# A change to a kernel

A Trainium2 kernel in Tile for eight cores. Each change is traced through the code before it is run; then its result is given, and at the end why.

## The inputs

From the reference program:

~~~python
D_MODEL = 2048
BATCH = 1
SEQ = 512
DEPTH = 1
GRID_W = 64
CTX_LEN = 256
EPS = 1e-6
N_MOD = 6
M_HEADS = 4
M_HEAD_DIM = 256
M_WIDTH = M_HEADS * M_HEAD_DIM
M_CHUNK = 64
M_GATES = 4 * M_HEADS
M_COLS = 4 * M_WIDTH + M_GATES
CV_WIDTH = D_MODEL - M_WIDTH
CV_KSIZE = 31
CV_COLS = 2 * CV_WIDTH
D_MIX = M_WIDTH + CV_WIDTH
N_COLS = M_COLS + CV_COLS
PEER_HEADS = 8
PEER_NKEYS = 128
PEER_EXPERTS = PEER_NKEYS * PEER_NKEYS
PEER_QDIM = 256
PEER_HALF = PEER_QDIM // 2
PEER_TOPK = 16
PEER_BLOCK = 128
kernel_name = 'hybrid_mlstm_conformer_peer_dit'
_drawn_inputs = setup_float32
def setup_float32(seed: int = 0) -> dict:
    key = jax.random.key(0)
    ks = jax.random.split(key, 24)
    D = D_MODEL
    def nrm(k, shape, s):
        return jax.random.normal(k, shape, jnp.float32) * s
    gate_base = jnp.concatenate([jnp.zeros((M_HEADS,), jnp.float32), jnp.linspace(3.0, 6.0, M_HEADS, dtype=jnp.float32),
                                 jnp.zeros((M_HEADS,), jnp.float32), jnp.linspace(3.0, 6.0, M_HEADS, dtype=jnp.float32)])
    return {
        'x': nrm(ks[0], (BATCH, SEQ, D), 1.0),
        'c': nrm(ks[1], (BATCH, D), 1.0),
        'ctx': nrm(ks[2], (BATCH, CTX_LEN, D), 1.0),
        'c_ctx': nrm(ks[3], (D,), 1.0),
        'w_mod': nrm(ks[4], (DEPTH, D, N_MOD * D), 0.5 * D ** -0.5),
        'b_mod': nrm(ks[5], (DEPTH, N_MOD * D), 0.02),
        'g_mix': 1.0 + nrm(ks[6], (DEPTH, D), 0.02),
        'g_ffn': 1.0 + nrm(ks[7], (DEPTH, D), 0.02),
        'w_in': nrm(ks[8], (DEPTH, D, N_COLS), D ** -0.5),
        'b_gate': gate_base + nrm(ks[9], (DEPTH, M_GATES), 0.1),
        'g_mhn': 1.0 + nrm(ks[10], (DEPTH, M_WIDTH), 0.02),
        'conv_w': nrm(ks[11], (DEPTH, CV_KSIZE, CV_WIDTH), CV_KSIZE ** -0.5),
        'conv_b': nrm(ks[12], (DEPTH, CV_WIDTH), 0.02),
        'cn_g': 1.0 + nrm(ks[13], (DEPTH, CV_WIDTH), 0.02),
        'cn_b': nrm(ks[14], (DEPTH, CV_WIDTH), 0.02),
        'w_out': nrm(ks[15], (DEPTH, D_MIX, D), D_MIX ** -0.5),
        'w_query': nrm(ks[16], (DEPTH, D, PEER_HEADS * PEER_QDIM), D ** -0.5),
        'sub_keys': nrm(ks[17], (DEPTH, 2, PEER_NKEYS, PEER_HALF), PEER_HALF ** -0.5),
        'u_emb': nrm(ks[18], (DEPTH, PEER_EXPERTS, D), D ** -0.5),
        'v_emb': nrm(ks[19], (DEPTH, PEER_EXPERTS, D), 1.0),
        'g_final': 1.0 + nrm(ks[20], (D,), 0.02),
    }
def setup_float32(seed=0):
    import zlib
    import numpy as np
    out = dict(_drawn_inputs(seed))
    spreads = {}
    factors = {'g_mix': 3.34,
     'g_mhn': 67.899,
     'conv_b': 4.159,
     'cn_g': 56.284,
     'cn_b': 60.404,
     'g_final': 23.435,
     'g_ffn': 11.752}
    for name, (base, spread) in spreads.items():
        noise = np.random.default_rng([zlib.crc32(name.encode()), seed]).standard_normal(out[name].shape)
        drawn = base * np.exp(spread * noise) if base else spread * noise
        out[name] = __import__('jax').numpy.asarray(drawn.astype(out[name].dtype))
    for name, factor in factors.items():
        out[name] = (out[name] * factor).astype(out[name].dtype)
    return out
def setup_inputs():
    return {k: jnp.asarray(v).astype(jnp.bfloat16) for k, v in setup_float32(0).items()}
~~~

## The kernel

This version passes the check below. Parts that the changes do not touch are left out, as marked.

~~~python
import ml_dtypes
import numpy as np
import concourse.bass as bass
import concourse.tile as tile
from concourse import mybir
from concourse.kernels.custom_comms.mesh import (
    tile_mesh_allgather_device,
    tile_mesh_alltoall_device,
    tile_mesh_einops_device,
)
BF = mybir.dt.bfloat16
F32 = mybir.dt.float32
U32 = mybir.dt.uint32
ACT = mybir.ActivationFunctionType
OP = mybir.AluOpType
GROUPS = [list(range(8))]
EPS = 1e-6
BIG = 1e30
POOL = 190 * 1024
ALL8 = ("core_a", "core_b", "hbm")
ET = mybir.EngineType
def input_shard_spec():
    return {
        "x": (None, None, ALL8),
        "ctx": (None, None, ALL8),
        "w_out": (None, None, ALL8),
        "w_query": (None, None, ALL8),
        "u_emb": (None, ALL8, None),
        "v_emb": (None, ALL8, None),
        "b_gate": (None, None),
    }
def tables():
    ident = np.eye(128, dtype=np.float32)
    iota = np.tile(np.arange(128, dtype=np.float32)[None, :], (128, 1))
# ... lines 35 to 44 left out
def kernel(tc: tile.TileContext, ins: dict, outs: list) -> None:
# ... lines 46 to 56 left out
    out = outs[0][0]
    def ag(o, i, pat, stream=None, **sizes):
        tile_mesh_allgather_device(tc, o, i, pat, sizes=sizes or None, replica_groups=GROUPS, stream=stream)
    def a2a(o, i, pat, stream=None, **sizes):
        tile_mesh_alltoall_device(tc, o, i, pat, sizes=sizes or None, replica_groups=GROUPS, stream=stream)
    from contextlib import ExitStack
    with ExitStack() as es:
        cp = es.enter_context(tc.sbuf_pool(name="cp", bufs=1))
        pp = es.enter_context(tc.psum_pool(name="pp", bufs=1))
        es.enter_context(tc.manual_schedule(engines={ET.PE, ET.DVE, ET.Activation, ET.SP}))
        dp = es.enter_context(tc.tile_pool(name="dp", bufs=1, space=bass.MemoryType.DRAM))
# ... lines 68 to 70 left out
        def alloc(n, top=False):
            cand = [h for h in holes if h[1] - h[0] >= n]
            assert cand, (n, holes, sorted((v[0], v[1], k) for k, v in placed.items() if v[1] > 700))
            h = cand[-1] if top else cand[0]
            holes.remove(h)
            off = h[1] - n if top else h[0]
            rest = (h[0], off) if top else (off + n, h[1])
            if rest[1] > rest[0]:
                holes.append(rest)
            holes.sort()
            return off
        def give(off, n):
            holes.append((off, off + n))
            holes.sort()
            out_ = []
            for a, b in holes:
                if out_ and out_[-1][1] == a:
                    out_[-1] = (out_[-1][0], b)
                else:
                    out_.append((a, b))
            holes[:] = out_
        def T(shape, dt, name, bufs=1, top=False, off=None):
            n = int(np.prod(shape[1:])) * size_of[dt]
            n = (n + 31) // 32 * 32
            if name not in placed:
                placed[name] = (alloc(n * bufs, top) if off is None else off, n * bufs, off is None)
            return cp.tile(shape, dt, name=name, tag=name, bufs=bufs, offset=placed[name][0])
        def free(*names):
            for x in names:
                off, n, own = placed.pop(x)
                if own:
                    give(off, n)
        def after(dma, *insts):
            for x in insts:
                tc.add_manual_dep(
                    dma.ins, x.ins.name,
                    mybir.DependencyInfo(mybir.DependencyClass.Sync, mybir.DependencyReason.SCHED_ONLY),
                    reason="keep the queues free for the exchange",
                )
        def mm(shape=(128, 512), name="mm"):
            return pp.tile(list(shape), F32, name=name, tag="mm", bufs=3)
        def sm(shape=(128, 512), name="sm"):
            return pp.tile(list(shape), F32, name=name, tag="sm", bufs=3)
        def tpb(shape, name="tp"):
            return pp.tile(list(shape), BF, name=name, tag="tp", bufs=2)
        C_GFFN, C_GMHN, C_CB, C_CG, C_CBB, C_BM, C_CW = 0, 2, 4, 5, 6, 7, 15
# ... lines 117 to 119 left out
        def ldrow(t, r0, n, src, eng):
            return eng.dma_start(out=t[r0 : r0 + n, :], in_=src.rearrange("(a p) -> a p", p=128))
        def ld256(name, src):
            w = T([128, 16, 256], BF, name)
            return w, nc.sync.dma_start(out=w[:], in_=src)
        def ar(t):
            return t.rearrange("p (r a) c -> p a r c", a=2)
        def ld_in(name, c0, n):
            w = T([128, 16, n], BF, name)
            return w, nc.sync.dma_start(out=w[:], in_=w_in[:, :, bass.ds(c0, n)])
        def mod_cols(j):
            return w_mod[:, :, bass.ds(pid * 256 + j * 2048, 256)]
# ... lines 132 to 139 left out
        w_sc1, _ = ld256("wm1", mod_cols(1))
# ... lines 141 to 149 left out
        colsD = T([128, 20], F32, "colsD")
        cols = T([128, 46], F32, "cols")
        scol = T([128, 16, 2], F32, "scol")
        SH = T([128, 16, 4], BF, "SH")
# ... lines 154 to 165 left out
        def ldwk(h):
            return nc.sync.dma_start(out=ar(wk[:])[:, h], in_=ar(w_in)[:, h, :, bass.ds(pid * 128 + 1024, 128)])
# ... lines 168 to 174 left out
        for a in range(2):
            ps = pp.tile([128, 768], BF, name="xps", tag=("sm", "tp")[a], bufs=(3, 2)[a])
# ... lines 177 to 182 left out
        sg = T([128, 32], F32, "sg")
        nc.scalar.activation(sg[:], colsC[:, 0:32], ACT.Sigmoid)
        silf = T([128, 32], F32, "silf")
        nc.vector.tensor_mul(silf[:], sg[:], colsC[:, 0:32])
# ... lines 187 to 189 left out
        g_x0 = nc.vector.tensor_copy(xTo[:, 0, 0:256], xps[0][:, 0:256])
        ag(xT[:, 0:8, 0:256], xTo[:, 0, 0:256], "R p t -> S p R t", "x0")
        def mod_mm(w):
            ps = sm((128, 2, 4), "mod_ps")
            for a in range(2):
                for k in range(16):
                    nc.tensor.matmul(ps[:, a, :], w[:, k, a * 128 : a * 128 + 128], sil[:, :, k], start=(k == 0), stop=(k == 15))
            return ps
        def mod_own(w, bias, name, between=None):
            ps = mod_mm(w)
            if between:
                between()
            return mod_ev(ps, bias, name)
        def mod_ev(ps, bias, name):
            t = T([128, 2, 2], F32, "modt", bufs=2)
            o = T([128, 2, 2], F32, name)
            nc.vector.tensor_copy(t[:], ps[:, :, 2:4])
            nc.vector.tensor_add(o[:], ps[:, :, 0:2], t[:])
            last[0] = nc.vector.tensor_tensor(o[:], o[:], bias.unsqueeze(2).to_broadcast([128, 2, 2]), op=OP.add)
            return o
        last = [None]
        g_cd = []
        def cols_d():
            cps_d = tpb([128, 20], "colsD_ps")
            nc.tensor.transpose(cps_d[:], rowsD[:], ident[:20, :20])
            g_cd.append(nc.vector.tensor_copy(colsD[:], cps_d[:]))
        m_sc1 = mod_own(w_sc1, colsD[:, 18:20], "m_sc1", cols_d)
        scall = T([128, 8, 2, 2], F32, "scall")
        ag(scall[:], m_sc1[:], "R p c v -> S p R c v", "a")
        nc.vector.tensor_copy(xTo[:, 0, 256:768], xps[0][:, 256:768])
        ag(xT[:, 0:8, 256:768], xTo[:, 0, 256:768], "R p t -> S p R t", "x2")
        gmixb = colsD[:, 0:16].rearrange("p (r a) -> p r a", a=2).unsqueeze(3).to_broadcast([128, 8, 2, 2])
        sc4 = scol[:].rearrange("p (r a) v -> p r a v", a=2)
        nc.vector.tensor_scalar(sc4, scall[:], 1.0, None, op0=OP.add)
        have_sc = nc.vector.tensor_mul(sc4, sc4, gmixb)
        after(ldwk(1), g_cd[0])
        for tt in range(6):
            junk = T([128, 256], BF, "junk", bufs=2)
            sq = nc.scalar.activation(junk[:], xo[:, tt, :], ACT.Square, accum_out=ss[:, tt : tt + 1])
            if tt == 5:
                after(sq, last[0])
        ag(ssa[:], ss[:], "R p t -> S p R t", "s")
        g_x1 = nc.scalar.copy(xTo[:, 1, :], xps[1][:])
        ag(xT[:, 8:16, :], xTo[:, 1, :], "R p t -> S p R t", "x1")
        upad = T([128, 8, 94], BF, "upad")
        after(nc.gpsimd.memset(upad[:], 0.0), have_sc)
        bgc = T([128, 1], F32, "bgc")
        bgb = T([128, 1], BF, "bgb")
        after(nc.gpsimd.memset(bgb[:], 0.0), have_sc)
        GROW = (0, 64, 32, 96)
        wgz = T([128, 16, 128], BF, "wgz")
        after(nc.gpsimd.memset(wgz[:], 0.0), have_sc)
        selm = T([64, 2, 128], F32, "selm")
        after(nc.gpsimd.memset(selm[:], 0.0), have_sc)
        for d in range(2):
            after(nc.gpsimd.memset(selm[32 * d : 32 * d + 1, d, :], 1.0), have_sc)
        wg = T([128, 16, 16], BF, "wg")
        g_wg = nc.sync.dma_start(out=wg[:], in_=w_in[:, :, 4096:4112])
        after(g_wg, g_x1)
        wvg = T([128, 16, 132], BF, "wvg")
        nc.sync.dma_start(out=wvg[:, :, 0:128], in_=w_in[:, :, bass.ds(pid * 128 + 2048, 128)])
        placed["wm0"] = (alloc(8192, True), 8192, True)
        w_sh1, _ = ld256("wm0", mod_cols(0))
        wq, _ = ld_in("wq", head * 256, 256)
# ... lines 254 to 264 left out
        wca, _ = ld_in("wca", pid * 128 + 4112, 128)
        kps = [mm(), mm()]
        def sbc(k0, k1, v, n):
            return scol[:, k0:k1, v : v + 1].to_broadcast([128, k1 - k0, n])
        def xk(k):
            return xT[:, k % 2 * 8 + k // 2, :]
        def kscale(c):
            a, r4 = c // 2, slice(c % 2 * 4, c % 2 * 4 + 4)
            ts = []
            for v in (1, 0):
                t = T([128, 4, 128], F32, f"kt{v}", bufs=2)
                sc = ar(scol[:])[:, a, r4, v : v + 1].to_broadcast([128, 4, 128])
                nc.vector.tensor_tensor(t[:], ar(wk[:])[:, a, r4, :], sc, op=OP.mult)
                nc.scalar.copy(wkS[:, v, 0, 4 * c : 4 * c + 4, :], t[:])
                ts.append((v, t))
            for v, t in ts:
                nc.vector.tensor_tensor(wkS[:, v, 1, 4 * c : 4 * c + 4, :], t[:], wkS[:, v, 0, 4 * c : 4 * c + 4, :], op=OP.subtract)
        def kmm(c):
            for v in (1, 0):
                s0, n = (256, 512) if v == 0 else (0, 256)
                for k in range(4 * c, 4 * c + 4):
                    for i in range(2):
                        nc.tensor.matmul(kps[v][:, 0:n], wkS[:, v, i, k, :], xT[:, k, s0 : s0 + n], start=(k == 0 and i == 0), stop=(k == 15 and i == 1))
        def vscale(v, eng):
            after(eng.tensor_tensor(wvS[:, v, :, 0:128], wvg[:, :, 0:128], sbc(0, 16, v, 128), op=OP.mult), g_rt)
            gtmp = T([128, 16, 4], F32, "gtmp", bufs=2)
            eng.tensor_tensor(gtmp[:], wvg[:, :, 128:132], sbc(0, 16, v, 4), op=OP.mult)
            eng.tensor_copy(wvS[:, v, :, 128:132], gtmp[:])
            eng.tensor_tensor(wvS[:, v, :, 132:136], gtmp[:], wvS[:, v, :, 128:132], op=OP.subtract)
        def qscale(k0, k1):
            for k in range(k0, k1):
                nc.scalar.activation(wqS[:, 0, k, :], wq[:, k, :], ACT.Copy, scale=scol[:, k, 0:1])
                nc.vector.scalar_tensor_tensor(wqS[:, 1, k, :], wq[:, k, :], scol[:, k, 0:1], wqS[:, 0, k, :], op0=OP.mult, op1=OP.subtract)
        def hi_lo(src, n, name):
            hl = T([128, 2, n], BF, name)
            nc.vector.tensor_copy(hl[:, 0, :], src)
            nc.vector.tensor_tensor(hl[:, 1, :], src, hl[:, 0, :], op=OP.subtract)
            return hl
        def bcast_hl(dst_ps, hl, c):
            for i in range(2):
                nc.tensor.matmul(dst_ps, hl[:, i, c : c + 1].to_broadcast([128, 128]), ident[:], start=(i == 0), stop=(i == 1))
        kscale(0)
        kscale(1)
        kmm(0)
        nc.vector.tensor_reduce(rt[:], ssa[:].rearrange("p r t -> p t r"), axis=mybir.AxisListType.X, op=OP.add)
        nc.vector.tensor_scalar(rt[:], rt[:], 1.0 / 2048, EPS, op0=OP.mult, op1=OP.add)
        g_rt = nc.gpsimd.tensor_tensor(rt[:], rt[:], mhalf[:, 0:6], op=OP.pow)
        kscale(2)
        kmm(1)
        Rbc = T([128, 768], F32, "Rbc")
        rth = hi_lo(rt[:], 6, "rth")
        kscale(3)
        for b in range(2):
            rps = sm((128, 3, 128), "rps")
            for j in range(3):
                bcast_hl(rps[:, j, :], rth, b * 3 + j)
            nc.scalar.copy(Rbc[:, b * 384 : b * 384 + 384], rps[:].rearrange("p a b -> p (a b)"))
        kmm(2)
# ... lines 323 to 326 left out
        kmm(3)
        m_sh1 = mod_own(w_sh1, colsD[:, 16:18], "m_sh1")
        shall = T([128, 8, 2, 2], F32, "shall")
        ag(shall[:], m_sh1[:], "R p c v -> S p R c v", "a")
        SH5 = SH[:].rearrange("p (r a) v -> p r a v", a=2)
        nc.vector.tensor_copy(SH5[:, :, :, 0:2], shall[:])
        have_sh = nc.vector.tensor_sub(SH5[:, :, :, 2:4], shall[:], SH5[:, :, :, 0:2])
        vps = {}
        def vmm(b):
            ps = vps[b] = mm((128, 3, 136), "vps") if b else pp.tile([128, 3, 136], F32, name="vps", tag="tp", bufs=2)
            for j in range(3):
                tt = b * 3 + j
                for k in range(16):
                    nc.tensor.matmul(ps[:, j, :], xk(k)[:, tt * 128 : tt * 128 + 128], wvS[:, int(tt < 2), k, :], start=(k == 0), stop=(k == 15))
# ... lines 341 to 348 left out
        def bcast_rows(dst_ps, col):
            nc.tensor.matmul(dst_ps, col.to_broadcast([128, 128]), identf[:], start=True, stop=True)
        nc.vector.tensor_copy(Ro[:], Rbc[:, bass.ds(256 + half * 256, 256)])
        nc.vector.tensor_scalar(Rq[:], Ro[:], 1.0 / 16, None, op0=OP.mult)
        KT = T([128, 2, 2, 768], BF, "KT", top=True)
        QT = T([128, 2, 2, 256], BF, "QT", top=True)
        V = T([128, 6, 257], BF, "V", top=True)
        after(nc.gpsimd.memset(V[:, :, 256:257], 1.0), have_sc)
        so = T([128, 2, 256], F32, "so", top=True)
        acol = T([128, 6, 2], F32, "acol")
# ... lines 359 to 362 left out
        def bias_cols(w, ct, name):
            ps = sm((128, 4), "bps")
            for k in range(16):
                nc.tensor.matmul(ps[:], w[:, k, ct * 128 : ct * 128 + 128], SH[:, k, :], start=(k == 0), stop=(k == 15))
            b = T([128, 2], F32, name)
            tmp = T([128, 2], F32, "btmp", bufs=2)
            nc.vector.tensor_copy(tmp[:], ps[:, 2:4])
            nc.vector.tensor_add(b[:], ps[:, 0:2], tmp[:])
            return b
        def evac_hl(ps, n, R, bias, hi_dst, lo_dst):
            t = T([128, 512], F32, "evt", bufs=3, top=True)
            nc.vector.tensor_tensor(t[:, 0:n], ps, R, op=OP.mult)
            nc.scalar.activation(hi_dst, t[:, 0:n], ACT.Identity, bias=bias)
            nc.vector.scalar_tensor_tensor(lo_dst, t[:, 0:n], bias, hi_dst, op0=OP.add, op1=OP.subtract)
        after(d_wcb, have_sh)
        wo, d = ld_in("wo", head * 256 + 3072, 256)
        after(d, have_sh)
        woS = T([128, 16, 256], BF, "woS")
        w_late = {}
        w_late[2], _ = ld256("wm2", mod_cols(2))
        k_off = placed["wkS"][0]
        KTo = T([128, 2, 768], BF, "KTo", off=k_off + 0)
# ... lines 385 to 390 left out
        kd = dp.tile([8, 128, 2, 768], BF, name="kd", tag="kd")
        ag(kd[:], KTo[:], "R p a t -> S R p a t", "k")
        Bc = T([64, 768], F32, "Bc", off=k_off + 13824)
        after(nc.gpsimd.memset(Bc[:], 0.0), have_sh)
        cps_b = tpb([128, 46], "cols_ps")
        nc.tensor.transpose(cps_b[:], rowsB[:], ident[:46, :46])
        nc.vector.tensor_copy(cols[:], cps_b[:])
        for j in range(31):
            nc.gpsimd.tensor_scalar(diag[:, j, :], ident[:], cols[:, C_CW + j : C_CW + j + 1], None, op0=OP.mult)
        nc.gpsimd.tensor_tensor(woS[:], wo[:], sbc(0, 16, 0, 256), op=OP.mult)
        gt = T([128, 6, 128], F32, "gt")
        after(nc.gpsimd.memset(gt[:], 0.0), have_sh)
        irow = T([64, 768], F32, "irow", off=k_off + 4608)
        frow = T([64, 768], F32, "frow", off=k_off + 7680)
# ... lines 405 to 409 left out
        def qproj(ct):
            ps = mm()
            for i in range(32):
                nc.tensor.matmul(ps[:, 0:256], wqS[:, i % 2, i // 2, ct * 128 : ct * 128 + 128], xk(i // 2)[:, own], start=(i == 0), stop=(i == 31))
            qst.append(ps)
        def qevac(ct):
            ps = qst[ct]
            qb = bias_cols(wq, ct, f"qb{ct}")
            nc.vector.tensor_scalar(qb[:], qb[:], 1.0 / 16, None, op0=OP.mult)
            evac_hl(ps[:, 0:256], 256, Rq[:], qb[:, 0:1], QT[:, 0, ct, :], QT[:, 1, ct, :])
# ... lines 420 to 434 left out
        nc.vector.tensor_copy(bgc[:], bgb[:])
        nc.vector.tensor_scalar(gbc[:], gbc[:], bgc[:], None, op0=OP.add)
        vb_ps = sm((128, 2, 128), "vb_ps")
        for v in range(2):
            bcast_rows(vb_ps[:, v, :], vbc[:, v : v + 1])
# ... lines 440 to 442 left out
        for b in range(2):
            gr = sm((128, 3, 128), "grow")
            for j in range(3):
                nc.tensor.transpose(gr[:, j, :], gt[:, b * 3 + j, :], identf[:])
            grs.append(gr[:].rearrange("p a b -> p (a b)"))
        segs = ((0, 0, 256, 1), (0, 256, 384, 0), (1, 0, 384, 0))
        for b, c0, c1, v in segs:
            nc.scalar.activation(frow[:, b * 384 + c0 : b * 384 + c1], grs[b][64:128, c0:c1], ACT.Identity, bias=gbc[64:128, v : v + 1])
        nc.scalar.activation(lf[:], frow[:], ACT.Abs)
        nc.scalar.activation(lf[:], lf[:], ACT.Exp, scale=-1.0)
        for b, c0, c1, v in segs:
            nc.vector.tensor_scalar(irow[:, b * 384 + c0 : b * 384 + c1], grs[b][0:64, c0:c1], gbc[0:64, v : v + 1], None, op0=OP.add)
        for tt in range(6):
            v = 1 if tt < 2 else 0
            vin = nc.vector.scalar_tensor_tensor(Vo[:, tt, :], vps[tt // 3][:, tt % 3, 0:128], rt[:, tt : tt + 1], vb[:, v, :], op0=OP.mult, op1=OP.add)
        qevac(0)
        nc.scalar.activation(lf[:], lf[:], ACT.Ln, bias=1.0)
        for k in range(16):
            nc.vector.tensor_scalar(wcbS[:, k, :], wcb[:, k, :], scol[:, k, 0:1], None, op0=OP.mult)
        qproj(1)
        free("wm0")
        w_late[3], d = ld256("wm3", mod_cols(3))
        after(d, vin)
        nc.sync.dma_start(out=mask[:], in_=t_mask[bass.ds(half, 1), :, :].rearrange("o p (d j t) -> (o p) d j t", d=2, j=4))
        for r in range(2):
            dkt = nc.sync.dma_start(out=KT[:, :, r, :], in_=kd[bass.ds(head * 2 + r, 1), :, :, :].rearrange("o p a t -> (o p) a t"))
        vd = dp.tile([8, 128, 6, 128], BF, name="vd", tag="vd")
        ag(vd[:], Vo[:], "R p a e -> S R p a e", "k2")
        for r in range(2):
            dv = nc.sync.dma_start(out=V[:, :, r * 128 : r * 128 + 128], in_=vd[bass.ds(head * 2 + r, 1), :, :, :].rearrange("o p a e -> (o p) a e"))
        nc.vector.scalar_tensor_tensor(lf[:], frow[:], 0.0, lf[:], op0=OP.min, op1=OP.subtract)
        def scan(dst, src, o0, o1):
            nc.vector.tensor_tensor_scan(dst[0:1, :], src[0:1, :], src[0:1, :], 0.0, op0=o0, op1=o1)
            a, b = slice(0, 256), slice(256, 768)
            nc.vector.tensor_tensor_scan(
                dst[32:33, a][:, ::-1], src[32:33, a][:, ::-1], src[32:33, a][:, ::-1], 0.0, op0=o0, op1=o1
            )
            nc.vector.tensor_tensor_scan(
                dst[32:33, b][:, ::-1], src[32:33, b][:, ::-1], src[32:33, b][:, ::-1], dst[32:33, 0:1], op0=o0, op1=o1
            )
        scan(Bc, lf, OP.add, OP.bypass)
        nc.vector.tensor_sub(irow[:], irow[:], Bc[:])
        tabs = []
        for w, wS, nm in ((wcb, wcbS, "cb1"), (wca, wcaS, "cb0")):
            cb = bias_cols(w, 0, nm)
            ps = mm()
            for k in range(16):
                nc.tensor.matmul(ps[:], wS[:, k, :], xk(k)[:, 256:768], start=(k == 0), stop=(k == 15))
            t = T([128, 512], F32, "evt", bufs=3, top=True)
            nc.vector.tensor_tensor(t[:], ps[:], Rbc[:, 256:768], op=OP.mult)
            if nm == "cb1":
                nc.scalar.activation(t[:], t[:], ACT.Sigmoid, bias=cb[:, 0:1])
            tabs.append((t, cb))
        nc.vector.scalar_tensor_tensor(
            upad[:, :, 15:79], tabs[1][0][:].rearrange("p (a b) -> p a b", a=8), tabs[1][1][:, 0:1],
            tabs[0][0][:].rearrange("p (a b) -> p a b", a=8), op0=OP.add, op1=OP.mult,
        )
        m_ga1 = mod_own(w_late[2], cols[:, C_BM : C_BM + 2], "m_ga1")
        m_sh2 = mod_own(w_late[3], cols[:, C_BM + 2 : C_BM + 4], "m_sh2")
        free("wm2", "wm3")
        sh2a = T([128, 8, 2], F32, "sh2a")
        ag(sh2a[:], m_sh2[:, :, 0], "R p c -> S p R c", "a")
        scan(frow, irow, OP.max, OP.max)
        nc.vector.tensor_copy(Mo[:], frow[:, bass.ds(256 + half * 256, 256)])
        nc.vector.tensor_add(exo[:], Mo[:], Bc[:, bass.ds(256 + half * 256, 256)])
        cps = mm(name="cps")
        def taps(j0, j1):
            for j in range(j0, j1):
                nc.tensor.matmul(cps[:].rearrange("p (a b) -> p a b", a=8), diag[:, j, :], upad[:, :, j : j + 64], start=(j == 0), stop=(j == 30))
        taps(0, 18)
        acol_ps = sm((128, 6, 2), "acol_ps")
        for tt in range(6):
            nc.tensor.matmul(acol_ps[:, tt, :], irow[:, tt * 128 : tt * 128 + 128], selm[:, :, 0], start=True, stop=True)
        nc.vector.tensor_copy(acol[:], acol_ps[:])
        ecol_ps = sm((128, 2, 2), "ecol_ps")
        for t2 in range(2):
            nc.tensor.matmul(ecol_ps[:, t2, :], exo[:, t2 * 128 : t2 * 128 + 128], selm[:, :, 0], start=True, stop=True)
        Mb_ps = sm((128, 2, 256), "Mb_ps")
        for d in range(2):
            nc.tensor.matmul(Mb_ps[:, d, :], selm[:, d, :], Mo[:], start=True, stop=True)
        nc.vector.tensor_copy(Mb[:], Mb_ps[:])
        qevac(1)
        taps(18, 31)
        nc.scalar.activation(emx[:], ecol_ps[:], ACT.Exp, scale=-1.0)
        free("m_sh1", "wk", "wvg", "wg", "wgz", "KTo", "Vo", "gt", "frow", "lf", "Bc", "vb")
        free("irow", "Mo", "exo", "selm", "Rq", "Rbc", "wq", "wca", "wcb", "wkS", "wvS", "wqS", "wcaS", "wcbS")
# ... lines 529 to 531 left out
        for j in (4, 5):
            w_late[j], _ = ld256(f"wm{j}", mod_cols(j))
        skn = T([128, 2, 128], BF, "skn")
        nc.sync.dma_start(out=skn[:], in_=ins["sub_keys"][0].rearrange("q n d -> n q d"))
        mall = T([128, 8, 2, 256], BF, "mall")
        cvall = T([128, 8, 512], BF, "cvall")
        wout, _ = ld256("wout", ins["w_out"][0].rearrange("(k p) c -> p k c", p=128))
        u_e = ins["u_emb"][0]
        uts = []
        uns = []
        def fetch(gate=None):
            i = len(uns)
            if i < 16:
# ... lines 545 to 551 left out
                if gate:
                    after(d, gate)
                uns.append(un)
        def fill_pe(tag="tp"):
            i = len(uts)
            if i == 16:
                return None
            uT = T([128, 16, 128], BF, f"uT{i}", off=uT_off + i * 4096)
            pss = []
            for kk in range(2):
                ps = pp.tile([128, 8, 128], BF, name="tp", tag=tag, bufs=2 if tag == "tp" else 3)
                for k in range(8):
                    nc.tensor.transpose(ps[:, k, :], uns[i][:, (kk * 8 + k) * 128 : (kk * 8 + k + 1) * 128], ident[:])
                pss.append(ps)
            uts.append(uT)
            return uT, pss
        def fill_ev(f, act_only=False):
            if f is None:
                return
            uT, pss = f
            for kk in range(2):
                if kk == 0 and not act_only:
                    nc.vector.tensor_copy(uT[:, 0:8, :], pss[0][:])
                else:
                    nc.scalar.copy(uT[:, kk * 8 : kk * 8 + 8, :], pss[kk][:])
            if len(uts) > 10:
                fetch()
        def fill(n, act_only=False, tag="tp"):
            for _ in range(n):
                fill_ev(fill_pe(tag), act_only)
        def oproj(ct):
            ob = bias_cols(wo, ct, f"ob{ct}")
            ps = mm()
            for k in range(16):
                nc.tensor.matmul(ps[:, 0:256], woS[:, k, ct * 128 : ct * 128 + 128], xk(k)[:, own], start=(k == 0), stop=(k == 15))
            t = T([128, 512], F32, "evt", bufs=3, top=True)
            nc.vector.tensor_tensor(t[:, 0:256], ps[:, 0:256], Ro[:], op=OP.mult)
            nc.scalar.activation(so[:, ct, :], t[:, 0:256], ACT.Sigmoid, bias=ob[:, 0:1])
        W = T([128, 2, 6, 256], F32, "W", off=uT_off + 48 * 1024)
        Ssb = T([128, 6, 256], F32, "Ssb", off=uT_off + 42 * 1024)
        Pb = T([128, 2, 6, 256], BF, "Pb", off=uT_off + 36 * 1024)
        def wdve(st):
            for d in range(2):
                nc.vector.scalar_tensor_tensor(
                    W[:, d, st, :], Mb[:, d, :], acol[:, st, d : d + 1], mask[:, d, st - 2, :], op0=OP.subtract, op1=OP.max
                )
        def wact(st):
            for d in range(2):
                if st < 2:
                    nc.scalar.activation(W[:, d, st, :], Mb[:, d, :], ACT.Exp, scale=-1.0, bias=acol[:, st, d : d + 1])
                else:
                    nc.scalar.activation(W[:, d, st, :], W[:, d, st, :], ACT.Exp, scale=-1.0)
        for st in (2, 3, 4, 5):
            wdve(st)
        for st in (0, 1, 2, 3):
            wact(st)
        y = T([128, 2, 512], F32, "y", off=uT_off + 60 * 1024)
        cbias = cols[:, C_CB : C_CB + 1]
        nc.scalar.activation(y[:, 0, :], cps[:], ACT.Identity, bias=cbias)
        yb = T([128, 2, 512], BF, "yb")
        nc.scalar.activation(yb[:, 1, :], cps[:], ACT.Square, bias=cbias)
        nc.scalar.activation(yb[:, 0, :], cps[:], ACT.Identity, bias=cbias)
        def scores_qk(st):
            ps = mm()
            i = 0
            for a, b in ((0, 0), (1, 0), (0, 1)):
                for dt in range(2):
                    nc.tensor.matmul(ps[:, 0:256], KT[:, a, dt, st * 128 : st * 128 + 128], QT[:, b, dt, :], start=(i == 0), stop=(i == 5))
                    i += 1
            nc.vector.tensor_copy(Ssb[:, st, :], ps[:, 0:256])
        scores_qk(0)
        scores_qk(1)
        scores_qk(2)
        wact(4)
        wact(5)
        scores_qk(3)
        scores_qk(4)
        scores_qk(5)
        cst_ps = sm((128, 2, 4), "cst_ps")
        for j in range(2):
            for tt in range(4):
                nc.tensor.matmul(cst_ps[:, j, tt : tt + 1], yb[:, j, tt * 128 : tt * 128 + 128], ones_b[:], start=True, stop=True)
        csto = T([128, 8], F32, "csto")
        g_cs = nc.vector.tensor_copy(csto[:], cst_ps[:].rearrange("p a b -> p (a b)"))
        csta = T([128, 8, 8], F32, "csta")
        ag(csta[:], csto[:], "R p f -> S p R f", "c")
        for _ in range(6):
            fetch(g_cs)
        nps = {}
        dinv = T([128, 2, 2], F32, "dinv")
        hss = T([128, 2], F32, "hss")
        hfs = [T([128, 256], F32, f"hf{t2}") for t2 in range(2)]
        def rpow(x, eps, n):
            nc.gpsimd.tensor_scalar(x, x, eps, None, op0=OP.add)
            nc.gpsimd.tensor_tensor(x, x, mhalf[:, 0:n], op=OP.pow)
        def numer(d):
            for t2 in range(2):
                ps = nps[d, t2] = mm((128, 257), "nps")
                for st in range(6):
                    nc.tensor.matmul(ps[:], Pb[:, d, st, t2 * 128 : t2 * 128 + 128], V[:, st, :], start=(st == 0), stop=(st == 5))
        def numer_ev(d):
            for t2 in range(2):
                ps, di = nps[d, t2], dinv[:, d, t2 : t2 + 1]
                nc.vector.tensor_scalar(di, ps[:, 256:257], -1.0, emx[:, t2, d : d + 1], op0=OP.mult, op1=OP.max)
                nc.vector.tensor_tensor(di, ps[:, 256:257], di, op=OP.max)
                nc.vector.reciprocal(di, di)
                if d == 0:
                    nc.vector.tensor_scalar(hfs[t2][:], ps[:, 0:256], di, None, op0=OP.mult)
                else:
                    nc.vector.scalar_tensor_tensor(hfs[t2][:], ps[:, 0:256], di, hfs[t2][:], op0=OP.mult, op1=OP.add)
                    hj = T([128, 256], BF, "hj", bufs=2)
                    nc.scalar.activation(hj[:], hfs[t2][:], ACT.Square, accum_out=hss[:, t2 : t2 + 1])
                    rpow(hss[:, t2 : t2 + 1], 256 * EPS, 1)
        def pb(d):
            for st in range(6):
                nc.vector.tensor_mul(Pb[:, d, st, :], Ssb[:, st, :], W[:, d, st, :])
        pb(0)
        cst = T([128, 8], F32, "cst")
        g_cst = nc.vector.tensor_reduce(cst[:], csta[:].rearrange("p r f -> p f r"), axis=mybir.AxisListType.X, op=OP.add)
        nc.vector.tensor_scalar(cst[:], cst[:], 1.0 / 1024, None, op0=OP.mult)
        cmu = cst[:, 0:4]
        crs = T([128, 4], F32, "crs")
        nc.vector.tensor_mul(crs[:], cmu, cmu)
        nc.vector.tensor_sub(crs[:], cst[:, 4:8], crs[:])
        nc.vector.tensor_scalar(crs[:], crs[:], 0.0, EPS, op0=OP.max, op1=OP.add)
        nc.gpsimd.tensor_tensor(crs[:], crs[:], mhalf[:, 0:4], op=OP.pow)
        cmh = hi_lo(cmu, 4, "cmh")
        skT = T([128, 2, 128], BF, "skT")
        sk_ps = tpb([128, 2, 128], "sk_ps")
        for q in range(2):
            nc.tensor.transpose(sk_ps[:, q, :], skn[:, q, :], ident[:])
        nc.vector.tensor_copy(skT[:], sk_ps[:])
        oproj(0)
        numer(0)
        pb(1)
        m_sc2 = mod_own(w_late[4], cols[:, C_BM + 4 : C_BM + 6], "m_sc2")
        m_ga2 = mod_own(w_late[5], cols[:, C_BM + 6 : C_BM + 8], "m_ga2")
        free("wm4", "wm5")
        gs2 = T([128, 2], F32, "gs2")
        nc.vector.scalar_tensor_tensor(gs2[:], m_sc2[:, :, 0], 1.0, cols[:, C_GFFN : C_GFFN + 2], op0=OP.add, op1=OP.mult)
        nc.vector.tensor_scalar(gs2[:], gs2[:], 2048.0**0.5, None, op0=OP.mult)
        wq2, d = ld256("wq2", ins["w_query"][0].rearrange("(k p) c -> p k c", p=128))
        after(d, g_cs)
        crh = hi_lo(crs[:], 4, "crh")
        numer_ev(0)
        cb_ps = [sm((128, 4, 128), "cb_ps") for _ in range(2)]
        oproj(1)
        for hl, ps in zip((cmh, crh), cb_ps):
            for tt in range(4):
                bcast_hl(ps[:, tt, :], hl, tt)
        numer(1)
        nc.vector.tensor_tensor(y[:, 0, :], y[:, 0, :], cb_ps[0][:].rearrange("p a b -> p (a b)"), op=OP.subtract)
        nc.vector.tensor_tensor(y[:, 0, :], y[:, 0, :], cb_ps[1][:].rearrange("p a b -> p (a b)"), op=OP.mult)
        nc.scalar.activation(y[:, 1, :], y[:, 0, :], ACT.Sigmoid, scale=cols[:, C_CG : C_CG + 1], bias=cols[:, C_CBB : C_CBB + 1])
        numer_ev(1)
        nc.vector.tensor_scalar(y[:, 0, :], y[:, 0, :], cols[:, C_CG : C_CG + 1], cols[:, C_CBB : C_CBB + 1], op0=OP.mult, op1=OP.add)
        cvT = T([128, 512], BF, "cvT")
        g_cv = nc.vector.tensor_mul(cvT[:], y[:, 0, :], y[:, 1, :])
        placed.pop("xT")
        h2_off = placed.pop("wo")[0]
        placed.pop("woS")
        free("Ro", "evt")
        free("W", "Ssb", "Pb", "KT", "QT", "mask", "diag", "Mb", "upad")
        ag(cvall[:], cvT[:], "R p t -> S p R t", "c")
        f0 = fill_pe()
        fill_ev(f0, act_only=True)
        f1 = fill_pe("sm")
        hT_ps = pp.tile([128, 2, 256], BF, name="hT_ps", tag="mm", bufs=3)
        mT = T([128, 2, 256], BF, "mT")
        for t2 in range(2):
            hn = T([128, 256], BF, "hn", bufs=2)
            nc.vector.tensor_scalar(hn[:], hfs[t2][:], hss[:, t2 : t2 + 1], 16.0, op0=OP.mult, op1=OP.mult)
            for et in range(2):
                nc.tensor.transpose(hT_ps[:, et, t2 * 128 : t2 * 128 + 128], hn[:, et * 128 : et * 128 + 128], ident[:])
        for et in range(2):
            g_mt = nc.vector.scalar_tensor_tensor(
                mT[:, et, :], hT_ps[:, et, :], cols[:, C_GMHN + et : C_GMHN + et + 1], so[:, et, :], op0=OP.mult, op1=OP.mult
            )
        ag(mall[:], mT[:], "R p e t -> S p R e t", "m")
        for _ in range(4):
            fetch(g_mt)
        fill_ev(f1)
        free("dinv", "hss", "hf0", "hf1", "hj", "hn", "mT")
        free("V", "so")
        ops_ = [mm(name="x1_ps") for _ in range(2)]
        def oproj_mm(ct, k0, k1):
            for kt in range(k0, k1):
                rhs = cvall[:, kt, :] if kt < 8 else mall[:, (kt - 8) // 2 * 2 : (kt - 8) // 2 * 2 + 2, kt % 2, :]
                nc.tensor.matmul(ops_[ct][:], wout[:, (kt + 8) % 16, ct * 128 : ct * 128 + 128], rhs, start=(kt == 0), stop=(kt == 15))
        fill(1)
        fill(1, tag="sm")
        for ct in range(2):
            oproj_mm(ct, 0, 8)
        x1T = T([128, 2, 512], F32, "x1T")
        sq2_ps = sm((128, 2, 4), "sq2_ps")
        h2 = T([128, 2, 8, 512], BF, "h2", off=h2_off)
        sqs, x1gs = [], []
        for ct in range(2):
            oproj_mm(ct, 8, 16)
            nc.vector.scalar_tensor_tensor(x1T[:, ct, :], ops_[ct][:], m_ga1[:, ct, 0:1], xTo[:, ct, 256:768], op0=OP.mult, op1=OP.add)
            sq = T([128, 512], BF, "sq", bufs=2)
            x1g = T([128, 512], BF, "h2o", bufs=2)
            if ct:
                nc.scalar.activation(sq[:], x1T[:, ct, :], ACT.Square)
            g_x1 = nc.scalar.activation(x1g[:], x1T[:, ct, :], ACT.Copy, scale=gs2[:, ct : ct + 1])
            if not ct:
                nc.scalar.activation(sq[:], x1T[:, ct, :], ACT.Square)
                ag(h2[:, ct, :, :], x1g[:], "R p t -> S p R t", f"h{ct}")
            sqs.append(sq)
            x1gs.append(x1g)
        sh2h = hi_lo(sh2a[:].rearrange("p r c -> p (r c)"), 16, "sh2h")
        f5 = None
        for ct in range(2):
            for tt in range(4):
                nc.tensor.matmul(sq2_ps[:, ct, tt : tt + 1], sqs[ct][:, tt * 128 : tt * 128 + 128], ones_b[:], start=True, stop=True)
            if not ct:
                f5 = fill_pe()
        sqo = T([128, 8], F32, "sqo")
        nc.vector.tensor_copy(sqo[:], sq2_ps[:].rearrange("p a b -> p (a b)"))
        sqa = T([128, 16, 4], F32, "sqa")
        ag(sqa[:].rearrange("p (r c) t -> p r (c t)", r=8), sqo[:], "R p f -> S p R f", "h")
        ag(h2[:, 1, :, :], x1gs[1][:], "R p t -> S p R t", "h1")
        for _ in range(3):
            fetch(g_x1)
        qb_ps = sm((128, 2, 2), "qb_ps")
        for q in range(2):
            for k in range(16):
                nc.tensor.matmul(qb_ps[:, q, :], wq2[:, k, q * 128 : q * 128 + 128], sh2h[:, :, k], start=(k == 0), stop=(k == 15))
        fill_ev(f5)
        fill(1)
        free("yb", "y", "csto", "csta", "cst", "crs", "cvT", "xTo")
        ga2 = T([128, 256], F32, "ga2")
        x1o = T([128, 4, 256], F32, "x1o")
        x1t = T([128, 4, 256], F32, "x1t")
        gao = T([16, 256], F32, "gao")
        def x1_exchange():
            for tt in range(4):
                ps = sm((128, 256), "x1ps")
                for ct in range(2):
                    nc.tensor.transpose(ps[:, ct * 128 : ct * 128 + 128], x1T[:, ct, tt * 128 : tt * 128 + 128], identf[:])
                if tt < 3:
                    nc.scalar.copy(x1t[:, tt, :], ps[:])
            return ps
        def x1_exchange2(ps):
            nc.scalar.copy(x1t[:, 3, :], ps[:])
            ga_ps = sm((16, 2, 128), "ga_ps")
            for a in range(2):
                nc.tensor.matmul(ga_ps[:, a, :], m_ga2[:, a, 0:1].to_broadcast([128, 16]), identf[:], start=True, stop=True)
            nc.scalar.copy(gao[:], ga_ps[:].rearrange("p a b -> p (a b)"))
            a2a(x1o[:], x1t[:], "R (S t) a f -> S (R t) a f", "c")
            ag(ga2[:], gao[:], "R t f -> S (R t) f", "c")
        r2 = T([128, 4], F32, "r2")
        nc.vector.tensor_reduce(r2[:], sqa[:].rearrange("p r t -> p t r"), axis=mybir.AxisListType.X, op=OP.add)
        rpow(r2[:], 2048 * EPS, 4)
        r2h = hi_lo(r2[:], 4, "r2h")
        qbt = T([128, 2, 2], F32, "qbt")
        qb = T([128, 2], F32, "qb")
        nc.vector.tensor_copy(qbt[:], qb_ps[:])
        nc.vector.tensor_add(qb[:], qbt[:, :, 0], qbt[:, :, 1])
        x1ps3 = x1_exchange()
        free("wout", "mall", "cvall")
        gact = T([128, 16, 512], BF, "gact")
        G = [T([128, 8, 16, 16], BF, f"G{tt}") for tt in range(4)]
        def h2k(j):
            return h2[:, j // 8, j % 8, :]
        def kof(j):
            return (j % 8) * 2 + j // 8
        qT = T([128, 2, 512], BF, "qT")
        qps = [mm(name="qps"), mm(name="qps")]
        def qmm(j, qs=(1, 0)):
            for q in qs:
                nc.tensor.matmul(qps[q][:], wq2[:, kof(j), q * 128 : q * 128 + 128], h2k(j), start=(j == 0), stop=(j == 15))
        def hscale(j):
            t = T([128, 512], F32, "h2t" if j % 4 < 3 else "h2u", bufs=3 if j % 4 < 3 else 1)
            (nc.gpsimd if j % 4 == 3 else nc.vector).tensor_tensor(t[:], h2k(j), R2[:], op=OP.mult)
            nc.scalar.activation(h2k(j), t[:], ACT.Identity, bias=sh2a[:, j % 8, j // 8 : j // 8 + 1])
        s4 = T([128, 4, 2, 128], F32, "s4")
        def scores(tt):
            ps = sm((128, 2, 128), "s_ps")
            for q in range(2):
                nc.tensor.matmul(ps[:, q, :], qT[:, q, tt * 128 : tt * 128 + 128], skT[:, q, :], start=True, stop=True)
            nc.scalar.copy(s4[:, tt, :, :], ps[:])
        qmm(0)
        qmm(1)
        r2_ps = sm((128, 4, 128), "r2_ps")
        for tt in range(4):
            bcast_hl(r2_ps[:, tt, :], r2h, tt)
        R2 = T([128, 512], F32, "R2")
        nc.vector.tensor_copy(R2[:], r2_ps[:].rearrange("p a b -> p (a b)"))
# ... lines 841 to 848 left out
        for q in (1, 0):
            t = T([128, 512], F32, "h2t", bufs=3)
            nc.vector.tensor_tensor(t[:], qps[q][:], R2[:], op=OP.mult)
            nc.scalar.activation(qT[:, q, :], t[:], ACT.Identity, bias=qb[:, q : q + 1])
        scores(0)
        for j in range(10, 16):
# ... lines 855 to 868 left out
        def topk(tt):
# ... lines 870 to 878 left out
            E = T([128, 128], BF, "E", bufs=2)
            nc.scalar.activation(E[:], s[:, 1, :], ACT.Exp, bias=nm[:, 1:2])
            w1 = T([128, 16], F32, "w1", bufs=2)
            nc.scalar.activation(w1[:], top[:, 0, :], ACT.Exp, bias=nm[:, 0:1])
            cand = T([128, 16, 16], F32, "cand", bufs=2)
            t2b = top[:, 1, :].unsqueeze(1).to_broadcast([128, 16, 16])
            nc.vector.tensor_tensor(cand[:], top[:, 0, :].unsqueeze(2).to_broadcast([128, 16, 16]), t2b, op=OP.add)
            best = T([128, 16], F32, "best", bufs=2)
            cw = T([128, 256], F32, "cw", bufs=2)
# ... lines 888 to 893 left out
            Z = T([128, 1], F32, "Z", bufs=2)
            ej = T([128, 16], F32, "ej", bufs=2)
            nc.scalar.activation(ej[:], best[:], ACT.Exp, bias=nmx[:], accum_out=Z[:])
            ix = T([128, 16], U32, "ix", bufs=2)
            for e in range(2):
# ... lines 899 to 903 left out
            cw3 = cw[:].rearrange("p (a b) -> p a b", a=16)
            nc.vector.tensor_tensor(cw3, cw3, t2b, op=OP.add)
            nc.vector.tensor_reduce(thr[:], cw3, axis=mybir.AxisListType.X, op=OP.min)
            nc.vector.reciprocal(Z[:], Z[:])
# ... lines 908 to 913 left out
            Q = T([128, 16, 128], BF, "Q", bufs=2)
# ... lines 915 to 921 left out
        def index_exchange(tt):
            scT_ps = sm((16, 128), "scT_ps")
            nc.tensor.transpose(scT_ps[:], st_[tt][0][:], identf[:])
            scT = T([16, 128], BF, "scT", bufs=2)
            nc.scalar.copy(scT[:], scT_ps[:])
            sr = T([128, 16], BF, "sr", bufs=2)
            a2a(sr[:], scT[:].rearrange("p (s t) -> p s t", s=8), "R a S t -> S (R a) t", "q")
            st_[tt].append(sr)
        def onehot(tt):
            P1 = T([128, 16, 128], BF, "P1")
            nc.vector.tensor_tensor(
                P1[:], iota[:].unsqueeze(1).to_broadcast([128, 16, 128]), st_[tt][2][:].unsqueeze(2).to_broadcast([128, 16, 128]), op=OP.is_equal
            )
            st_[tt].append(P1)
        def gates_out(tt):
            _, Qr, _, P1 = st_[tt]
            Gs = T([128, 8, 16, 16], BF, "Gs")
            for g in range(4):
                ps = sm((128, 4, 128), "g_ps")
                for u in range(4):
                    nc.tensor.matmul(ps[:, u, :], Qr[:, g * 4 + u, :], P1[:, g * 4 + u, :], start=True, stop=True)
# ... lines 943 to 951 left out
        def ffn1(i):
            if len(uts) < i + 7:
                fill(1, act_only=True)
            ps = mm()
            for j in range(16):
                nc.tensor.matmul(ps[:], uts[i][:, kof(j), :], h2k(j), start=(j == 0), stop=(j == 15))
            g = nc.scalar.activation(gact[:, i, :], ps[:], ACT.Gelu)
            while len(uns) == 16 and len(vts) < V_AT.get(i, 0):
                ldv(g)
        V_AT = {6: 2, 7: 4, 8: 6, 9: 8, 10: 10, 12: 14, 13: 16}
        def ldv(gate):
            a = (0, 2, 4, 6, 8, 14, 10, 12)[len(vts) // 2]
            v2 = T([128, 2, 2048], BF, f"v{a}", off=placed["Q"][0] if a == 14 else uT_off + a * 4096)
            after(nc.sync.dma_start(out=v2[:], in_=v_e[:, a : a + 2, :]), gate)
            vts[a], vts[a + 1] = v2[:, 0, :], v2[:, 1, :]
        topk(0)
        acts = {}
        def make_act(tt, groups):
            if tt not in acts:
                acts[tt] = T([128, 16, 128], BF, "act", bufs=2, off=un_off)
            for g in groups:
                gi = slice(4 * g, 4 * g + 4)
                nc.vector.tensor_tensor(
                    acts[tt][:, gi, :].rearrange("p i (r t) -> p i r t", r=8),
                    gact[:, gi, tt * 128 : tt * 128 + 128].rearrange("p i (r t) -> p i r t", r=8),
                    G[tt][:, :, gi, :].rearrange("p r i t -> p i r t"), op=OP.mult,
                )
# ... lines 979 to 993 left out
        def finish(tt):
# ... lines 995 to 1000 left out
            nc.vector.scalar_tensor_tensor(fj[:], yf[:], 1.0, yf[:], op0=OP.mult, op1=OP.mult, accum_out=fss[:])
            fps = sm((128, 1), "fps")
            nc.tensor.matmul(fps[:], blk[:], fss[:], start=True, stop=True)
            fr = T([128, 1], F32, "fr", bufs=2)
            nc.vector.tensor_scalar(fr[:], fps[:], 1.0 / 2048, EPS, op0=OP.mult, op1=OP.add)
            nc.gpsimd.tensor_tensor(fr[:], fr[:], mhalf[:, 0:1], op=OP.pow)
            ob = T([128, 256], BF, "obf", bufs=2)
            nc.vector.scalar_tensor_tensor(ob[:], yf[:], fr[:], gfb[:], op0=OP.mult, op1=OP.mult)
            oa = T([128, 2048], BF, "oa", bufs=2)
            ag(oa[:].rearrange("p (g f) -> p g f", g=8), ob[:], "R (g t) f -> S (R t) g f", "o", t=16)
            nc.sync.dma_start(out=out[tt * 128 : tt * 128 + 128, :], in_=oa[:])
        for tt in range(4):
            rs = T([128, 256], BF, "rs", bufs=2)
            for c in range(4):
                po = T([128, 2, 256], BF, "po", bufs=4)
                ps = mm()
                for i in range(16):
                    nc.tensor.matmul(ps[:], acts[tt][:, i, :], vts[i][:, c * 512 : c * 512 + 512], start=(i == 0), stop=(i == 15))
                pof = po[:].rearrange("p a b -> p (a b)")
                nc.scalar.copy(pof, ps[:])
                tile_mesh_einops_device(
                    tc, rs[c * 32 : c * 32 + 32, :], po[:], reduce="R (S t) g f -> S (g t) f", op=OP.add,
                    replica_groups=GROUPS, stream=f"r{c % 2}",
                )
# ... lines 1025 to 1031 left out
~~~

## The check

Each version is built for the chip and then run in the instruction-level simulator with its race detector on. The run must end, and the outputs must be finite and agree with the reference within bounds. A version can fail by a data race, a semaphore race, a deadlock, NaN or inf, wrong values, a read of memory that it has not written, or a refusal by the build. The simulator fills memory that was never written with NaN and refuses most reads of bytes that still belong to an earlier tile. Tile gives a tile its slot at its first write; tiles of one tag take their slots in the order in which the code first writes them, while other ready work may be reordered; a deadlock over slots is found when the kernel is built.

## Change 1, to the kernel above

~~~diff
--- before.py
+++ after.py
@@ -683,36 +683,38 @@
         nc.vector.tensor_copy(skT[:], sk_ps[:])
         oproj(0)
         numer(0)
+        crh = hi_lo(crs[:], 4, "crh")
         pb(1)
-        m_sc2 = mod_own(w_late[4], cols[:, C_BM + 4 : C_BM + 6], "m_sc2")
-        m_ga2 = mod_own(w_late[5], cols[:, C_BM + 6 : C_BM + 8], "m_ga2")
+        ps_sc2 = mod_mm(w_late[4])
+        ps_ga2 = mod_mm(w_late[5])
+        cb_ps = [pp.tile([128, 4, 128], F32, name="cb_ps", tag="tp", bufs=2) for _ in range(2)]
+        for hl, ps in zip((cmh, crh), cb_ps):
+            for tt in range(4):
+                bcast_hl(ps[:, tt, :], hl, tt)
+        numer_ev(0)
+        oproj(1)
+        numer(1)
+        nc.vector.tensor_tensor(y[:, 0, :], y[:, 0, :], cb_ps[0][:].rearrange("p a b -> p (a b)"), op=OP.subtract)
+        nc.vector.tensor_tensor(y[:, 0, :], y[:, 0, :], cb_ps[1][:].rearrange("p a b -> p (a b)"), op=OP.mult)
+        nc.scalar.activation(y[:, 1, :], y[:, 0, :], ACT.Sigmoid, scale=cols[:, C_CG : C_CG + 1], bias=cols[:, C_CBB : C_CBB + 1])
+        nc.vector.tensor_scalar(y[:, 0, :], y[:, 0, :], cols[:, C_CG : C_CG + 1], cols[:, C_CBB : C_CBB + 1], op0=OP.mult, op1=OP.add)
+        cvT = T([128, 512], BF, "cvT")
+        g_cv = nc.vector.tensor_mul(cvT[:], y[:, 0, :], y[:, 1, :])
+        ag(cvall[:], cvT[:], "R p t -> S p R t", "c")
+        m_sc2 = mod_ev(ps_sc2, cols[:, C_BM + 4 : C_BM + 6], "m_sc2")
+        m_ga2 = mod_ev(ps_ga2, cols[:, C_BM + 6 : C_BM + 8], "m_ga2")
         free("wm4", "wm5")
         gs2 = T([128, 2], F32, "gs2")
         nc.vector.scalar_tensor_tensor(gs2[:], m_sc2[:, :, 0], 1.0, cols[:, C_GFFN : C_GFFN + 2], op0=OP.add, op1=OP.mult)
         nc.vector.tensor_scalar(gs2[:], gs2[:], 2048.0**0.5, None, op0=OP.mult)
         wq2, d = ld256("wq2", ins["w_query"][0].rearrange("(k p) c -> p k c", p=128))
-        after(d, g_cs)
-        crh = hi_lo(crs[:], 4, "crh")
-        numer_ev(0)
-        cb_ps = [sm((128, 4, 128), "cb_ps") for _ in range(2)]
-        oproj(1)
-        for hl, ps in zip((cmh, crh), cb_ps):
-            for tt in range(4):
-                bcast_hl(ps[:, tt, :], hl, tt)
-        numer(1)
-        nc.vector.tensor_tensor(y[:, 0, :], y[:, 0, :], cb_ps[0][:].rearrange("p a b -> p (a b)"), op=OP.subtract)
-        nc.vector.tensor_tensor(y[:, 0, :], y[:, 0, :], cb_ps[1][:].rearrange("p a b -> p (a b)"), op=OP.mult)
-        nc.scalar.activation(y[:, 1, :], y[:, 0, :], ACT.Sigmoid, scale=cols[:, C_CG : C_CG + 1], bias=cols[:, C_CBB : C_CBB + 1])
+        after(d, g_cv)
         numer_ev(1)
-        nc.vector.tensor_scalar(y[:, 0, :], y[:, 0, :], cols[:, C_CG : C_CG + 1], cols[:, C_CBB : C_CBB + 1], op0=OP.mult, op1=OP.add)
-        cvT = T([128, 512], BF, "cvT")
-        g_cv = nc.vector.tensor_mul(cvT[:], y[:, 0, :], y[:, 1, :])
         placed.pop("xT")
         h2_off = placed.pop("wo")[0]
         placed.pop("woS")
         free("Ro", "evt")
         free("W", "Ssb", "Pb", "KT", "QT", "mask", "diag", "Mb", "upad")
-        ag(cvall[:], cvT[:], "R p t -> S p R t", "c")
         f0 = fill_pe()
         fill_ev(f0, act_only=True)
         f1 = fill_pe("sm")
~~~

### Trace

1. The diff, in order.
   - `crh = hi_lo(crs[:], 4, "crh")` moves ahead of `pb(1)`: DVE only, 32 bytes of SBUF.
   - Both `mod_own` calls split into `mod_mm` (PE, tag "sm") and a later `mod_ev` (DVE).
   - `cb_ps` becomes two F32 [128, 4, 128] tiles of tag "tp" instead of "sm", and its broadcasts go ahead of `oproj(1)` on PE.
   - `numer_ev(0)`, `oproj(1)`, `numer(1)`, the `y` chain, `cvT` and its exchange on stream "c" come before `mod_ev`, `free("wm4", "wm5")`, `gs2` and `wq2`.
   - `wq2` is gated by `g_cv` instead of `g_cs`; `numer_ev(1)` comes after it.

2. Does `crh` read a written `crs`? The gpsimd `pow` on `crs` is traced earlier, after DVE's max/add. DVE waits for gpsimd, whose input `crs` is earlier DVE work. The value is final and no cycle arises.

3. Tag "sm" has 3 slots. First writes run `cst_ps`, bps of `oproj(0)`, `ps_sc2`, `ps_ga2`, bps of `oproj(1)`, then two from `fill_pe("sm")`. Numbering from 0: cst 0, bps0 1, sc2 2, ga2 0, bps1 1. `ga2` needs `g_cs`, which is earlier on DVE. `bps1` needs bps0's evacuation inside `oproj(0)`, also earlier. Three tiles are live at most. The fill tiles take slots released by the reads in `oproj(1)` and `mod_ev`, which stand before the fills and wait only for matmuls already issued.

4. Tag "tp" has 2 slots. Bytes of `cb_ps`: 4·128·4 = 2048, exactly one bank; the BF fill tile is 8·128·2 = 2048, so the slot does not grow. `vps` already puts F32 in this tag. Both slots must be free: `sk_ps` is released by `nc.vector.tensor_copy(skT[:], sk_ps[:])`, ahead on DVE, and the visible earlier users (among them `vps`, `cols_ps`) were read long before. `f0 = fill_pe()` next needs both slots back; the DVE subtract and multiply on `y` release them, and the PE broadcasts that they wait on precede the fill.

5. Accumulation in a shared bank: `bcast_hl` for tt = 0 runs i = 0 (start) and i = 1 (stop), then tt = 1 starts, up to tt = 3. Each start clears written-bits of the bank, but the previous group is complete and its data stay, as the Trainium skill's PSUM page states. `mod_mm` closes a = 0 before a = 1 likewise. Splitting off the evacuation changes no flag.

6. Tag "mm", 3 slots: oproj(0) a, nps(0,0) b, nps(0,1) c, oproj(1) a, nps(1,0) b, nps(1,1) c. `numer(1)` waits for `numer_ev(0)`, placed before it on DVE; that waits for `numer(0)`, which needs only `pb(0)`. `Pb[:, 1]` is filled by `pb(1)`, also ahead. DVE reaches `numer_ev(1)` after `mod_ev`; `hT_ps` then gets a released slot.

7. Order on `y`: the Sigmoid on ACT reads `y[:, 0, :]`, and the in-place `tensor_scalar` on DVE follows. Formerly `numer_ev(1)` stood between. Does removing it remove a wait? The overwrite is a tracked write after read across engines, so Tile emits the wait itself. `cvT` then reads both halves through tracked dependencies.

8. Can SP block? `wq2` waits on `g_cv`, traced earlier. `g_cv` needs `csta` (peers' `csto`, sent earlier), `cb_ps`, and weights loaded earlier on SP. Nothing it needs is an SP transfer after `wq2`. The reused wm4 bytes are read only by `mod_mm`, traced before `free`. `wq2` is first read at `qb_ps`.

9. Exchange: `cvall` is allocated well before, and on stream "c" the order is still `csto`, `cvT`, then the x1 exchange. Is `cvT` final at the call? Its only writer is `g_cv`, on the line above. The frees that formerly preceded the `ag` are only Python bookkeeping.

10. SBUF: `cvT` (1024 bytes) is now placed while wm4 and wm5 (8192 each) still stand. The holes depend on omitted lines, so the total cannot be formed. `wq2` still finds 8192 bytes in what wm4 or wm5 gives back. One kilobyte is the only growth at that point.

11. Moved readers: `m_sc2` reaches `gs2` after `mod_ev`; `m_ga2` is first read in `x1_exchange2`. `oproj(1)` reads `xT`, `wo` and `woS` before their `placed.pop`. `emx`, `V` and `dinv` are untouched.

12. Weighing: no slot wait points forward, and every moved read follows its writer. The riskiest new access is the write of `cb_ps` into both "tp" banks; it is closed by `tensor_copy(skT[:], sk_ps[:])` before and by the two `y` operations ahead of `fill_pe()`. The residual doubt is placement of `cvT`. The forecast is a pass.

Verdict before the run: it passes the check (chance of passing: 87 in 100).

### Result

The version passed the check.

## Why change 1 passed

A near version deadlocked:

~~~text
concourse.bass_interp.DeadlockException: Deadlock detected!
Tile h2_1707 (needed by I-1723, InstRemoteDMABroadcastHostgenTriggerAnt from custom_comms/mesh.py::135) is waiting for a slot of tag 'h2' (without tag= or offset=, a tile's tag is its name) of pool 'cp' (bufs=1); live tiles on the bytes of that tag's free slots: woS_563, wo_561.
Tile cb_ps_1453 (needed by I-1462, InstMatmult from kernel.py::305) is waiting for a slot of tag 'mm' of pool 'pp' (bufs=3); all of that tag's slots are held by cb_ps_1452, nps_1363, nps_1370.
If the tiles on a line above must be live at the same time, raise bufs= for their tag or give some of them another tag.
[cut]
~~~

From that version to this one:

~~~diff
--- before.py
+++ after.py
@@ -688,10 +688,10 @@
         ps_sc2 = mod_mm(w_late[4])
         ps_ga2 = mod_mm(w_late[5])
-        cb_ps = [mm((128, 4, 128), "cb_ps") for _ in range(2)]
+        cb_ps = [pp.tile([128, 4, 128], F32, name="cb_ps", tag="tp", bufs=2) for _ in range(2)]
         for hl, ps in zip((cmh, crh), cb_ps):
             for tt in range(4):
                 bcast_hl(ps[:, tt, :], hl, tt)
+        numer_ev(0)
         oproj(1)
-        numer_ev(0)
         numer(1)
         nc.vector.tensor_tensor(y[:, 0, :], y[:, 0, :], cb_ps[0][:].rearrange("p a b -> p (a b)"), op=OP.subtract)
~~~

The place that could most easily have broken is the home of the two `cb_ps` tiles, since their broadcasts now stand on PE ahead of `oproj(1)` and `numer(1)`. The line that keeps it right is `cb_ps = [pp.tile([128, 4, 128], F32, name="cb_ps", tag="tp", bufs=2) for _ in range(2)]`. One "tp" slot was given back by `nc.vector.tensor_copy(skT[:], sk_ps[:])`, the other by the read of an earlier user, and they return to `fill_pe()` through the two `y` operations.

The near version took them from "mm". Its message says `cb_ps_1453` waits while `cb_ps_1452`, `nps_1363` and `nps_1370` hold all three slots; the two `nps` are those of `numer(0)`, since `numer(1)` stands after the blocked broadcast. Only `numer_ev(0)` frees these, and there it stood after `oproj(1)`, whose DVE reads need PE matmuls placed behind the blocked broadcast. With PE and DVE in manual order, that is a cycle. The `h2_1707` line follows from it: `oproj(1)` never finished with `wo` and `woS`.

Here "mm" holds `oproj(0)`, two `nps`, then `oproj(1)` in the slot of `oproj(0)`, and `numer_ev(0)` runs before `numer(1)` needs more. By this count either difference alone, the tag or the place of `numer_ev(0)`, seems enough; neither was run alone. The rule of slots per tag comes from the message.

On a chip. No chip run of this version is shown, and a pass in the simulator leaves that open.

The trace in hindsight. Step 4 decided it: both "tp" slots free before the broadcasts.

Step 6, "which needs only `pb(0)`": `numer(0)` also reads `V[:, st, :]` and needs two "mm" slots; all come earlier.

Step 10, "One kilobyte is the only growth at that point": before `free("wm4", "wm5")` stand also `crh` (32 bytes padded) and `ob1` (32), both formerly placed after it, so 1024 + 64 = 1088 bytes.

Step 10 rested on the left-out lines that set the holes, so placement was open; the result settles that `cvT` found room. Step 4's claim on earlier "tp" users covers the printed ones. Step 12 says that `tensor_copy(skT[:], sk_ps[:])` closes the write into both "tp" banks, but `sk_ps` is one tile and frees one slot; the other slot rests on those earlier users.

To carry over. When matmuls that fill new PSUM tiles move ahead on PE in a manual order, list the holders of every slot of their tag and check that, for as many slots as the new tiles need, the slot is free or its release, on whichever engine, does not stand behind work that needs later PE matmuls.
